# A change to a kernel

A Trainium2 kernel in Tile. Each change is traced through the code before it is run; then its result is given, and at the end why.

## The inputs

From the reference program:

~~~python
D_MODEL = 1024
BATCH = 1
SEQ = 256
DEPTH = 2
RET_HEADS = 4
RET_DK = 64
RET_DV = 128
RET_CHUNK = 128
ROPE_BASE = 10000.0
POOL_GROUPS = 4
POOL_DIM = 128
POOL_WINDOWS = (2, 4, 8, 16)
GDN_HEADS = 4
GDN_DK = 128
GDN_DV = 128
GDN_CONV = 4
GDN_CHUNK = 64
BRANCH_W = 512
N_BRANCH = 3
MOE_GROUPS = 4
MOE_EXPERTS_PER_GROUP = 4
MOE_TOP_K = 2
MOE_HIDDEN = 512
N_EXPERTS = MOE_GROUPS * MOE_EXPERTS_PER_GROUP
DEEPNORM_ALPHA = (2 * DEPTH) ** 0.25
DEEPNORM_BETA = (8 * DEPTH) ** -0.25
LN_EPS = 1e-5
RMS_EPS = 1e-6
IN_SIZES = (RET_HEADS * RET_DK, RET_HEADS * RET_DK, RET_HEADS * RET_DV, RET_HEADS * RET_DV,
            POOL_GROUPS * POOL_DIM,
            GDN_HEADS * GDN_DK, GDN_HEADS * GDN_DK, GDN_HEADS * GDN_DV, GDN_HEADS * GDN_DV,
            GDN_HEADS, GDN_HEADS,
            N_BRANCH * D_MODEL)
IN_COLS = sum(IN_SIZES)
kernel_name = "hybrid_retention_pool_gdn_hiermoe_deepnorm"
~~~

The reference program's inputs, by name, type and shape:

~~~text
x: float32 [1, 256, 1024]
w_in: float32 [2, 1024, 7176]
pool_w: float32 [2, 4, 128, 128]
pool_scale: float32 [2, 512]
conv_w: float32 [2, 4, 1536]
A_log: float32 [2, 4]
dt_bias: float32 [2, 4]
gdn_norm_w: float32 [2, 128]
w_branch: float32 [2, 3, 512, 1024]
w_out: float32 [2, 1024, 1024]
ln1_g: float32 [2, 1024]
ln1_b: float32 [2, 1024]
router_coarse_w: float32 [2, 1024, 4]
router_coarse_b: float32 [2, 4]
router_fine_w: float32 [2, 1024, 16]
router_fine_b: float32 [2, 16]
w_gate: float32 [2, 16, 1024, 512]
w_up: float32 [2, 16, 1024, 512]
w_down: float32 [2, 16, 512, 1024]
ln2_g: float32 [2, 1024]
ln2_b: float32 [2, 1024]
~~~

## The kernel

This version passes the check below. Parts that the changes do not touch are left out, as marked.

~~~python
import math
from contextlib import ExitStack
import numpy as np
import concourse.bass as bass
import concourse.tile as tile
from concourse import mybir
from concourse._compat import with_exitstack
F32 = mybir.dt.float32
F32R = mybir.dt.float32r
I32 = mybir.dt.int32
BF16 = mybir.dt.bfloat16
AF = mybir.ActivationFunctionType
ALU = mybir.AluOpType
AX = mybir.AxisListType
ET = mybir.EngineType
PSUM = bass.MemoryType.PSUM
P = 128
T = 256
D = 1024
DEPTH = 2
ALPHA = (2 * DEPTH) ** 0.25
LN_EPS = 1e-5
RMS_EPS = 1e-6
WINDOWS = (2, 4, 8, 16)
SLOTS = 32
NE = 16
BIG = 1e30
REST = 9
WIDE = P + SLOTS
COL = {"rqk": 0, "rv": 512, "rg": 1024, "pu": 1536, "gq": 2048, "gk": 2560, "gv": 3072, "gz": 3584,
       "ba": 4096, "gate": 4104}
GROUPS = (0, 2, 1, 3)
CONST = {}
CONST_W = 0
for _n, _w in (("ident", P), ("sel8", 8), ("selr", 20), ("sel4", 4), ("iota", P), ("before", 80),
               ("quad", 4), ("mhalf", 16)):
    CONST[_n] = (CONST_W, _w)
    CONST_W += _w
FIRST_W = CONST["iota"][0]
# ... lines 40 to 47 left out
def make_consts():
    c = np.zeros((P, CONST_W), np.float32)
    def put(name, a):
        o, w = CONST[name]
        c[:, o:o + w] = np.asarray(a, np.float64).reshape(P, w)
    j = np.arange(P)[:, None]
    i = np.arange(P)[None, :]
    causal = (j <= i) & (j // 64 == i // 64)
    put("ident", np.eye(P))
    put("lt", causal)
    put("maskd", np.where(causal, 0.0, -BIG))
# ... lines 59 to 66 left out
    for w in WINDOWS:
        cnt = np.minimum(t + 1, w)
        band.append(((t - j >= 0) & (t - j < w)) / cnt - (t == j))
    band2 = [((i - j >= 0) & (i - j < w)) / w - (i == j) for w in WINDOWS]
    put("band", np.concatenate([np.concatenate(band, 1), np.concatenate(band2, 1)], 1))
# ... lines 72 to 87 left out
def trunk(ctx: ExitStack, tc: tile.TileContext, x, w_in, pool_w, pool_scale, conv_w, A_log, dt_bias, gdn_norm_w,
# ... lines 89 to 92 left out
    cpool = ctx.enter_context(tc.tile_pool(name="cpool", bufs=1))
    pool = ctx.enter_context(tc.tile_pool(name="pool", bufs=1))
    pa = ctx.enter_context(tc.tile_pool(name="pa", bufs=4, space=PSUM))
    pt = ctx.enter_context(tc.tile_pool(name="pt", bufs=3, space=PSUM))
    pg_ = ctx.enter_context(tc.tile_pool(name="pg", bufs=1, space=PSUM))
    uid = [0]
    def mk(shape, tag, dt=F32, bufs=1, pool_=None):
        uid[0] += 1
        return (pool_ or pool).tile(shape, dt, tag=tag, name=f"{tag}_{uid[0]}", bufs=bufs)
    def ps_a():
        return mk([P, 512], "a", bufs=4, pool_=pa)
    turn = [0]
    def ps_t():
        turn[0] += 1
        if turn[0] % 4 == 0:
            return mk([P, 512], "g", bufs=1, pool_=pg_)
        return mk([P, 512], "t", bufs=3, pool_=pt)
    def ps4():
        return ps_t().rearrange("p (h i) -> p h i", h=4)
    def ps2():
        return ps_t().rearrange("p (h i) -> p h i", h=2)
    def page(tag, dt=F32, bufs=1, n=1024):
        return mk([P, n], tag, dt, bufs)
    def h4(t):
        return t.rearrange("p (h i) -> p h i", h=4)
    def bh4(t):
        return t.rearrange("p (b h i) -> p b h i", b=2, h=4)
    def dump(name, ap):
        if name in dbg:
            nc.gpsimd.dma_start(dbg[name], ap)
    def small(tag, shape, dt=F32, bufs=1):
        return mk(shape, "s_" + tag, dt, bufs)
    xt = cpool.tile([P, 2, D], F32, name="xt")
    cst = cpool.tile([P, DENSE_0], F32, name="cst")
    R = [mk([P, 2048], f"R{i}") for i in range(5)]
    lead = [R[0].rearrange("p (a b) -> p a b", a=4)]
    for b in range(2):
        nc.sync.dma_start(xt[:, b, :], x[0, b * P:(b + 1) * P, :])
        if b == 0:
            nc.sync.dma_start(cst[:, 0:FIRST_W], consts[:, 0:FIRST_W])
# ... lines 133 to 138 left out
    def nxt(slots):
        slots.append(slots.pop(0))
        return slots[-1]
    def slots(dt):
        return [mk([P, 2048], n, dt) for n in ("X1", "X2", "W0", "W1")]
    def C(name):
        o, w = CONST[name]
        if o < DENSE_0:
            return cst[:, o:o + w]
        if o < DENSE_1:
            return Mb[8][:, o - DENSE_0:o - DENSE_0 + w]
        return Mb[9][:, o - DENSE_1:o - DENSE_1 + w]
    ident, lt, maskd, tri, ones = C("ident"), C("lt"), C("maskd"), C("tri"), C("ones")
    sel8, selr, sel4 = C("sel8"), C("selr"), C("sel4")
    mlev = C("mlev").rearrange("p (l i) -> p l i", l=2)
# ... lines 154 to 159 left out
    chan = cpool.tile([P, 104], F32, name="chan")
    trib = cpool.tile([P, P], BF16, name="trib")
    onesb = cpool.tile([P, P], BF16, name="onesb")
    def load_prep():
        nc.sync.dma_start(cst[:, FIRST_W:], consts[:, FIRST_W:DENSE_0])
        prep = page("zs", bufs=2, n=512)
        nc.sync.dma_start(prep[0:96, 0:P], conv_w.rearrange("l i (c p) -> (l i c) p", p=P))
        nc.sync.dma_start(prep[96:104, 0:P], pool_scale.rearrange("l (g p) -> (l g) p", p=P))
        pch = ps_t()
        nc.vector.memset(onesb, 1.0)
        nc.tensor.transpose(pch[:, 0:104], prep[0:104, 0:P], ident[0:104, 0:104])
        nc.vector.tensor_copy(chan, pch[:, 0:104])
    ring = R[1:] + R[:1]
    def pieces(src, cond=None, slot=None):
        r = slot
        if r is None:
            r = ring.pop(0)
            ring.append(r)
        views, parts, at = [], [], 0
        for piece in r if type(r) is tuple else (r,):
            k = piece.shape[1] * src.shape[1] // 2048
            views.append(piece.rearrange("p (a b) -> p a b", a=k))
            parts.append(src[:, at:at + k, :])
            at += k
        def issue():
            for v, part in zip(views, parts):
                nc.sync.dma_start(v, part, **({} if cond is None else {"cond": cond}))
        return views, issue
    def unit(src):
        views, issue = pieces(src)
        issue()
        return views[0]
    def kp(ap2):
        return ap2.rearrange("(k p) c -> p k c", p=P)
    last_pow, last_eps = [None], [None]
    def rstd_of(src_var, n, eps, tag, tag_v=None):
        ve = small(tag_v or tag + "v", [P, n])
        last_eps[0] = nc.vector.tensor_scalar_add(ve, src_var, eps)
        r = small(tag, [P, n])
        last_pow[0] = nc.gpsimd.tensor_tensor(r, ve, C("mhalf")[:, 0:n], op=ALU.pow)
        return r
    def moments(b, halves):
        st = small("lnst", [P, 2, 6], bufs=2)
        mv = small("lnmv", [P, 2], bufs=2)
        for c in range(2):
            nc.vector.bn_stats(st[:, c, :], halves[c])
        nc.vector.bn_aggr(mv, st)
        return mv, rstd_of(mv[:, 1:2], 1, LN_EPS, *(("w1", "e2") if b else ("lnr", "lnrv")))
    def normalize(b, halves, mv, r, g_bc, b_bc, on_dve=(0, 1)):
        if len(on_dve) < 2:
            nmr = small("nmr", [P, 1])
            nc.gpsimd.tensor_scalar(nmr, r, mv[:, 0:1], -1.0, op0=ALU.mult, op1=ALU.mult)
            s = slice(512, 1024)
            nc.scalar.activation(xt[:, b, s], halves[1], AF.Identity, bias=nmr, scale=r)
            nc.gpsimd.tensor_mul(xt[:, b, s], xt[:, b, s], g_bc[:, s])
            nc.gpsimd.tensor_add(xt[:, b, s], xt[:, b, s], b_bc[:, s])
        for c in on_dve:
            s = slice(512 * c, 512 * c + 512)
            nc.vector.scalar_tensor_tensor(xt[:, b, s], halves[c], mv[:, 0:1], g_bc[:, s], op0=ALU.subtract, op1=ALU.mult)
        for c in on_dve:
            s = slice(512 * c, 512 * c + 512)
            nc.vector.scalar_tensor_tensor(xt[:, b, s], xt[:, b, s], r, b_bc[:, s], op0=ALU.mult, op1=ALU.add)
    def bcast(t, src, n):
        nc.gpsimd.dma_start(t[:, 0:n], src.to_broadcast([P, n]))
        return t[:, 0:n]
    def transpose_rows(src, b, evac):
        s = src.rearrange("p (k c) -> p k c", k=8)
        for q in range(2):
            p = ps4()
            for j in range(4):
                done = nc.tensor.transpose(p[:, j, :], s[:, 4 * q + j, :], ident)
            evac(p, slice(4 * q, 4 * q + 4), slice(b * P, (b + 1) * P))
        return done
    def split_evac(hi, lo):
        def f(p, ks, ts_):
            nc.scalar.copy(hi[:, ks, ts_], p)
            nc.vector.tensor_sub(lo[:, ks, ts_], p, hi[:, ks, ts_])
        return f
    def split_w(src, n=None):
        wh = nxt(whs)
        wl = nxt(wls)
        h, lo = (wh, wl) if n is None else (w.rearrange("p (k n) -> p k n", n=n) for w in (wh, wl))
        nc.scalar.copy(h, src)
        nc.vector.tensor_sub(lo, src, h)
        return wh, wl
    def mm3(acc, hi, lo, wh, wl, first, last):
        nc.tensor.matmul(acc, hi, wh, start=first, stop=False)
        nc.tensor.matmul(acc, lo, wh, start=False, stop=False)
        nc.tensor.matmul(acc, hi, wl, start=False, stop=last)
    def mh(t):
        return t[:, None, :].to_broadcast([P, 4, P])
    def flat(v):
        return v.rearrange("p a b -> p (a b)")
    tbs = [slice(0, P), slice(P, T)]
    for l in range(DEPTH):
        X1, X2, W0, W1 = slots(F32R)
        whs[:] = [W0[:, 0:1024], W0[:, 1024:2048], mk([P, 1024], "W2", F32R)]
        wls[:] = [W1[:, 0:1024], W1[:, 1024:2048]]
        xh, xl = (t.rearrange("p (k t) -> p k t", k=8) for t in (X1, X2))
        for b in range(2):
            transpose_rows(xt[:, b, :], b, split_evac(xh, xl))
        def proj(c0):
            acc = [ps_a(), ps_a()]
            for hf in range(2):
                u = lead.pop() if lead else unit(kp(w_in[l])[:, 4 * hf:4 * hf + 4, c0:c0 + 512])
                for q in range(2):
                    wh, wl = split_w(flat(u[:, 2 * q:2 * q + 2, :]))
                    for kk in range(2):
                        k = 4 * hf + 2 * q + kk
                        s = slice(kk * 512, kk * 512 + 512)
                        for b in range(2):
                            mm3(acc[b], xh[:, k, tbs[b]], xl[:, k, tbs[b]], wh[:, s], wl[:, s], k == 0, k == 7)
            return acc
        def gdn_conv(which, ci, cv):
            acc = proj(COL[which])
            tok = nxt(toks).rearrange("p (b c) -> p b c", b=2)
            for b in range(2):
                nc.scalar.copy(tok[:, b, :], acc[b])
            if l == 0 and ci == 1:
                load_prep()
            if ci == 2:
                nc.sync.dma_start(Mb[8][:, 0:DENSE_1 - DENSE_0], consts[:, DENSE_0:DENSE_1])
                nc.sync.dma_start(Mb[9][:, 0:CONST_W - DENSE_1], consts[:, DENSE_1:CONST_W])
            for hp in range(2):
                p = ps2()
                for hh in range(2):
                    h = 2 * hp + hh
                    for b in range(2):
                        nc.tensor.transpose(p[:, hh, tbs[b]], tok[:, b, h * P:(h + 1) * P], ident)
                for hh in range(2):
                    h = 2 * hp + hh
                    def w(i):
                        c = l * 48 + i * 12 + ci * 4 + h
                        return chan[:, c:c + 1]
                    nc.scalar.activation(cv[:, h, :], p[:, hh, :], AF.Identity, scale=w(3))
                    for s in (1, 2, 3):
                        nc.vector.scalar_tensor_tensor(cv[:, h, s:], p[:, hh, 0:T - s], w(3 - s), cv[:, h, s:],
                                                       op0=ALU.mult, op1=ALU.add)
            nc.scalar.activation(flat(cv), flat(cv), AF.Silu)
            return cv
        K = gdn_conv("gk", 1, h4(Mb[0][:, 0:1024]))
        Q = gdn_conv("gq", 0, h4(Mb[0][:, 1024:2048]))
        V = gdn_conv("gv", 2, h4(Mb[5][:, 0:1024]))
        def sm(tag, shape=None):
            return small(tag, shape or [P, 2, 4])
        wba = sm("wsm", [P, 8, 32])
        nc.vector.memset(wba, 0.0)
        nc.gpsimd.dma_start(wba[:, :, 0:8], kp(w_in[l])[:, :, COL["ba"]:COL["ba"] + 8])
        p = ps_t()
        for i in range(2):
            for xp, src in enumerate((xh, xl)):
                for j in range(4):
                    k = 4 * i + j
                    nc.tensor.matmul(p[32 * j:32 * j + 32, 0:T], wba[:, k, :], src[:, k, :].bitcast(F32),
                                     start=i == 0 and xp == 0, stop=i == 1 and xp == 1, tile_position=(0, 32 * j))
        part = page("t2", bufs=2, n=512)
        nc.scalar.copy(part[:, 0:T], p[:, 0:T])
        pba = ps_t()[:, 0:16].rearrange("p (b c) -> p b c", b=2)
        for b in range(2):
            nc.tensor.matmul(pba[:, b, :], part[:, tbs[b]], sel8, start=True, stop=True)
        wr = small("wsm", [P, 8, 32])
        nc.vector.memset(wr, 0.0)
        nc.gpsimd.dma_start(wr[:, :, 0:4], kp(rc_w[l]))
        nc.gpsimd.dma_start(wr[:, :, 4:20], kp(rf_w[l]))
        ea = bcast(sm("ea", [P, 4]), A_log[l:l + 1, :], 4)
        dtb = bcast(sm("dtb", [P, 4]), dt_bias[l:l + 1, :], 4)
        def bc2(t):
            return t[:, None, :].to_broadcast([P, 2, 4])
        beta, xa, nx, ex, sp, z2, g = (sm(n) for n in ("beta", "xa", "nx", "ex", "sp", "z2", "g"))
        nc.scalar.activation(ea, ea, AF.Exp)
        nc.scalar.activation(beta, pba[:, :, 0:4], AF.Exp, scale=-1.0)
        nc.vector.tensor_scalar_add(beta, beta, 1.0)
        nc.vector.reciprocal(beta, beta)
        nc.vector.tensor_tensor(xa, pba[:, :, 4:8], bc2(dtb), op=ALU.add)
        nc.vector.scalar_tensor_tensor(nx, xa, -1.0, xa, op0=ALU.mult, op1=ALU.min)
        nc.scalar.activation(ex, nx, AF.Exp)
        nc.vector.tensor_scalar_add(nx, ex, 2.0)
# ... lines 337 to 340 left out
        for c in (13, 11, 9, 7, 5, 3):
            nc.vector.scalar_tensor_tensor(sp, sp, 1.0 / c, z2, op0=ALU.add, op1=ALU.mult)
        nc.vector.scalar_tensor_tensor(sp, sp, 1.0, ex, op0=ALU.add, op1=ALU.mult)
        nc.vector.tensor_scalar_max(xa, xa, 0.0)
        nc.vector.scalar_tensor_tensor(sp, sp, 2.0, xa, op0=ALU.mult, op1=ALU.add)
        nc.vector.scalar_tensor_tensor(g, sp, -1.0, bc2(ea), op0=ALU.mult, op1=ALU.mult)
        p = ps_t()
        for s, src in ((0, K), (1, Q)):
            sq = page(f"mix{s}").rearrange("p (h t) -> p h t", h=4)
            nc.scalar.activation(flat(sq), flat(src), AF.Square)
            for hp in range(2):
                j = 2 * s + hp
# ... lines 353 to 365 left out
        rr = sm("rr", [P, 2, 2, 4])
        nc.gpsimd.tensor_tensor(rr.rearrange("p s b h -> p (s b h)"), rv_.rearrange("p s b q g -> p (s b q g)"),
                                C("mhalf"), op=ALU.pow)
        brk, rqs = sm("brk"), sm("rqs")
        nc.vector.tensor_mul(brk, beta, rr[:, 0])
        nc.vector.tensor_scalar_mul(rqs, rr[:, 1], P ** -0.5)
        U, E = bh4(Mb[1][:, 0:1024]), bh4(Mb[1][:, 1024:2048])
# ... lines 373 to 380 left out
        for b in range(2):
            gb = ps4()
            for h in range(4):
                nc.tensor.transpose(gb[:, h, :], gp[:, b, h:h + 1].to_broadcast([P, P]), ident)
            nc.scalar.activation(E[:, b], gb, AF.Exp)
            nc.vector.tensor_sub(skd[0:64, b, :], gb[0:64, :, 63], gp[0:64, b, :])
            nc.vector.tensor_sub(skd[64:128, b, :], gb[64:128, :, 127], gp[64:128, b, :])
            for h in range(4):
                nc.vector.scalar_tensor_tensor(Dm[:, b, h, :], gb[:, h, :], gp[:, b, h:h + 1], maskd,
                                               op0=ALU.subtract, op1=ALU.min)
            nc.scalar.activation(Dm[:, b], Dm[:, b], AF.Exp)
            nc.gpsimd.tensor_mul(Dm[:, b], Dm[:, b], rr[:, 0, b, :, None].to_broadcast([P, 4, P]))
        nc.scalar.activation(egp, gp, AF.Exp)
        nc.scalar.activation(skd, skd, AF.Exp)
        nc.vector.tensor_mul(skd, skd, rr[:, 0])
        nc.vector.tensor_mul(skb, brk, egp)
        for b in range(2):
# ... lines 398 to 403 left out
            for h in range(4):
                nc.tensor.transpose(p[:, h, :], brk[:, b, h:h + 1].to_broadcast([P, P]), ident)
            nc.vector.tensor_tensor(Dm[:, b], p, Dm[:, b], op=ALU.mult)
            p = ps4()
            for h in range(4):
                nc.tensor.matmul(p[:, h, :], K[:, h, tb], K[:, h, tb], start=True, stop=True)
            nc.vector.tensor_mul(U[:, b], p, Dm[:, b])
        for b in range(2):
            tb = tbs[b]
            p = ps4()
            for h in range(4):
                nc.tensor.transpose(p[:, h, :], K[:, h, tb], ident)
            for h in range(4):
                nc.scalar.activation(kbe[:, b, h, :], p[:, h, :], AF.Identity, scale=skb[:, b, h:h + 1])
                nc.vector.tensor_scalar_mul(kdec[:, b, h, :], p[:, h, :], skd[:, b, h:h + 1])
            p = ps4()
            for h in range(4):
                nc.tensor.transpose(p[:, h, :], V[:, h, tb], ident)
            for h in range(4):
                nc.scalar.activation(vb[:, b, h, :], p[:, h, :], AF.Identity, scale=beta[:, b, h:h + 1])
            nc.gpsimd.tensor_mul(Q[:, :, tb], Q[:, :, tb], E[:, b])
        blk = C("blk")
        if l == 0:
# ... lines 427 to 430 left out
        for q in range(4):
            r = slice(32 * q, 32 * q + 32)
            nc.scalar.activation(Ud[r], Uu[r, :, 32 * q:32 * q + 16], AF.Identity, scale=blk[r, 2 * q:2 * q + 1])
            nc.vector.scalar_tensor_tensor(Ud[r], Uu[r, :, 32 * q + 16:32 * q + 32], blk[r, 2 * q + 1:2 * q + 2],
# ... lines 435 to 469 left out
        WT = bh4(Mb[0][:, 0:1024])
        UU = U
# ... lines 472 to 481 left out
        GO = bh4(Mb[5][:, 0:1024])
        oss = sm("oss")
        for b in range(2):
            po = ps4()
            vn = h4(page("ul", bufs=2, n=512))
            for c in range(2):
# ... lines 488 to 490 left out
                if zero:
                    vsrc = UU[:, 0]
                else:
                    p = ps4()
                    for h in range(4):
# ... lines 496 to 507 left out
                if zero:
                    nc.vector.tensor_copy(Sst, p)
                else:
                    last = 64 * c + 63
                    for h in range(4):
                        nc.vector.scalar_tensor_tensor(Sst[:, h, :], Sst[:, h, :], E[:, b, h, last:last + 1],
                                                       p[:, h, :], op0=ALU.mult, op1=ALU.add)
            junk = page("t2", bufs=2, n=512)
            for h in range(4):
                nc.scalar.activation(GO[:, b, h, :], po[:, h, :], AF.Identity, scale=rqs[:, b, h:h + 1])
                nc.scalar.activation(junk[:, 0:P], GO[:, b, h, :], AF.Square, accum_out=oss[:, b, h:h + 1])
        mixed = [None, None]
        def new_y():
            return mk([P, 4, T], "yh", F32R), mk([P, 4, T], "yl", F32R)
        def lift(r, yh, yl):
            first = mixed[0] is None
            if first:
                mixed[:] = [page(f"mix{b}") for b in range(2)]
            gates = [nxt(toks) for b in range(2)]
            for half in range(2):
# ... lines 528 to 532 left out
            for half in range(2):
                s = slice(half * 512, half * 512 + 512)
                ws = [split_w(u[:, :, s], 512) for u in us]
                order = [(k, b) for k in range(2) for b in range(2)] + [(k, b) for b in range(2) for k in (2, 3)]
                for k, b in order:
                    wh, wl = ws[k // 2]
                    c = slice(k % 2 * 512, k % 2 * 512 + 512)
                    mm3(acc[b][half], yh[:, k, tbs[b]], yl[:, k, tbs[b]], wh[:, c], wl[:, c], k == 0, k == 3)
                for b in range(2):
                    if first:
                        nc.vector.tensor_tensor(mixed[b][:, s], acc[b][half], gates[b][:, s], op=ALU.mult)
                    else:
                        nc.vector.tensor_tensor(gates[b][:, s], acc[b][half], gates[b][:, s], op=ALU.mult)
                        done = (nc.gpsimd if r == 0 else nc.vector).tensor_add(mixed[b][:, s], mixed[b][:, s],
                                                                               gates[b][:, s])
            return None if first else done
        def transpose_y(src, b, yh, yl):
            p = ps4()
            for h in range(4):
                nc.tensor.transpose(p[:, h, :], src[:, h, :], ident)
            nc.scalar.copy(yh[:, :, tbs[b]], p)
            nc.vector.tensor_sub(yl[:, :, tbs[b]], p, yh[:, :, tbs[b]])
# ... lines 555 to 564 left out
        for b in range(2):
            src = rtok[:, b, :].rearrange("p (h s f) -> p h s f", h=8, s=2)
            dst = rot[:, b, :].rearrange("p (h s f) -> p h s f", h=8, s=2)
            xc = page("t2", bufs=2, n=512).rearrange("p (h s f) -> p h s f", h=8, s=2)
            xs = page("t2", bufs=2, n=512).rearrange("p (h s f) -> p h s f", h=8, s=2)
            nc.gpsimd.tensor_mul(xc, src, cosb[:, b, None, None, :].to_broadcast([P, 8, 2, 32]))
            (nc.vector if b else nc.gpsimd).tensor_mul(xs, src, sinb[:, b, None, None, :].to_broadcast([P, 8, 2, 32]))
            nc.vector.tensor_sub(dst[:, :, 0, :], xc[:, :, 0, :], xs[:, :, 1, :])
            nc.vector.tensor_add(dst[:, :, 1, :], xs[:, :, 0, :], xc[:, :, 1, :])
            p = ps4()
            for j in range(4):
                nc.tensor.transpose(p[:, j, :], rot[:, b, j * P:(j + 1) * P], ident)
            nc.scalar.copy(qkT[:, :, tbs[b]], p)
        nc.vector.tensor_scalar_mul(oss, oss, 1.0 / P)
        orr = rstd_of(oss.rearrange("p b h -> p (b h)"), 8, RMS_EPS, "orr")
        orr = orr.rearrange("p (b h) -> p b h", b=2)
        dump(f"gdn_o{l}", GO)
        sc0 = Mb[7][:, 1024:2048].rearrange("p (h t) -> p h t", h=4)
        sc1 = h4(page("t2", bufs=2, n=512))
        for hh in range(2):
            r = slice(64 * hh, 64 * hh + 64)
            p = ps2()
            p1 = ps_t()[:, 0:T].rearrange("p (h i) -> p h i", h=2)
# ... lines 588 to 594 left out
        for b in range(2):
# ... lines 596 to 601 left out
            for h in range(4):
                nc.vector.bn_stats(rst[:, 4 * b + h, :], ro[:, b, h, :])
                nc.vector.bn_aggr(rmv[:, 4 * b + h, :], rst[:, 4 * b + h, :])
        rrs = rstd_of(rmv[:, :, 1], 8, LN_EPS, "rrs")
        acc = proj(COL["rg"])
        sg = bh4(Mb[6][:, 1024:2048])
# ... lines 608 to 613 left out
        pw = h4(Mb[5][:, 1536:2048])
        nc.gpsimd.dma_start(pw, pool_w[l].rearrange("g c d -> c g d"))
        pT = sc0
        yh, yl = new_y()
        for q in range(2):
            p = ps2()
            for gg in range(2):
                gi = 2 * q + gg
                gs = slice(gi * P, (gi + 1) * P)
                nc.tensor.matmul(p[:, gg, 0:P], pu[:, 0, gs], band0[:, gi, 0:P], start=True, stop=True)
                nc.tensor.matmul(p[:, gg, P:T], pu[:, 0, gs], band0[:, gi, P:T], start=True, stop=False)
                nc.tensor.matmul(p[:, gg, P:T], pu[:, 1, gs], band1[:, gi, :], start=False, stop=True)
            nc.scalar.copy(pT[:, 2 * q:2 * q + 2, :], p)
            p = ps2()
            for gg in range(2):
                gi = 2 * q + gg
                nc.tensor.matmul(p[:, gg, :], pw[:, gi, :], pT[:, gi, :], start=True, stop=True)
            for gg in range(2):
                gi = 2 * q + gg
                psc = chan[:, 96 + 4 * l + gi:97 + 4 * l + gi]
                nc.scalar.activation(yh[:, gi, :], p[:, gg, :], AF.Identity, scale=psc)
                nc.vector.scalar_tensor_tensor(yl[:, gi, :], p[:, gg, :], psc, yh[:, gi, :],
                                               op0=ALU.mult, op1=ALU.subtract)
        for b in range(2):
            for h in range(4):
                nc.vector.tensor_scalar(ro[:, b, h, :], ro[:, b, h, :], rmv[:, 4 * b + h, 0:1],
                                        rrs[:, 4 * b + h:4 * b + h + 1], op0=ALU.subtract, op1=ALU.mult)
            nc.gpsimd.tensor_mul(ro[:, b], ro[:, b], sg[:, b])
        dump(f"ret{l}", ro)
        lift(1, yh, yl)
        yh, yl = new_y()
        for b in range(2):
            transpose_y(ro[:, b], b, yh, yl)
        lift(0, yh, yl)
        acc = proj(COL["gz"])
        nwb = bcast(sm("row", [P, P]), gdn_norm_w[l:l + 1, :], P)
        nwz = Dm
        for b in range(2):
            nc.scalar.activation(nwz[:, b], h4(acc[b]), AF.Silu)
            nc.gpsimd.tensor_mul(nwz[:, b], nwz[:, b], mh(nwb))
            for h in range(4):
                nc.vector.scalar_tensor_tensor(GO[:, b, h, :], GO[:, b, h, :], orr[:, b, h:h + 1], nwz[:, b, h, :],
                                               op0=ALU.mult, op1=ALU.mult)
        yh, yl = new_y()
        for b in range(2):
            transpose_y(GO[:, b], b, yh, yl)
        lifted = lift(2, yh, yl)
        for b in range(2):
            dump(f"mixed{l}_{b}", mixed[b])
        mxh, mxl = xh, xl
        for b in range(2):
            transpose_rows(mixed[b], b, split_evac(mxh, mxl))
        lng = bcast(nxt(toks), ln1_g[l:l + 1, :], D)
        lnb = bcast(nxt(toks), ln1_b[l:l + 1, :], D)
        acc = [[ps_a(), ps_a()], [ps_a(), ps_a()]]
        sides = [slice(0, 512), slice(512, 1024)]
        def mix(k, b, half, w):
            s = sides[half]
            mm3(acc[b][half], mxh[:, k, tbs[b]], mxl[:, k, tbs[b]], w[0][:, s], w[1][:, s], k == 0, k == 7)
        ws = []
        for u4 in range(4):
            u = unit(kp(w_out[l])[:, 2 * u4:2 * u4 + 2, :])
            if u4 == 2:
                whs.append(mk([P, 1024], "yh", F32R))
                wls += [mk([P, 1024], t, F32R) for t in ("yl", "mix1")]
            for kk in range(2):
                with tc.issue_after(lifted.ins):
                    ws.append(split_w(u[:, kk, :]))
            if u4 < 2:
                for k in (2 * u4, 2 * u4 + 1):
                    for b in range(2):
                        for half in range(2):
                            mix(k, b, half, ws[k])
        for k in range(4, 8):
            for half in range(2):
                mix(k, 0, half, ws[k])
        for half in range(2):
            for k in range(4, 8):
                mix(k, 1, half, ws[k])
        for b in range(2):
            for half in range(2):
                s = sides[half]
                nc.vector.scalar_tensor_tensor(xt[:, b, s], xt[:, b, s], ALPHA, acc[b][half], op0=ALU.mult, op1=ALU.add)
            halves = [xt[:, b, s] for s in sides]
            normalize(b, halves, *moments(b, halves), lng, lnb, (0, 1) if b else (0,))
        dump(f"x1_{l}", xt)
        acc = [[ps_a(), ps_a()], [ps_a(), ps_a()]]
        aid = small("row", [P, P])
        nc.gpsimd.tensor_scalar_mul(aid, ident, ALPHA)
        def start_acc(b, half, after=None):
            with tc.issue_after(after.ins) if after else ExitStack():
                nc.tensor.matmul(acc[b][half], aid, xt[:, b, half * 512:half * 512 + 512], start=True, stop=False)
        rbn, rb = small("rbn", [P, 20]), small("rb", [P, 20])
        nc.gpsimd.dma_start(rbn[:, 0:4], rc_b[l:l + 1, :].to_broadcast([P, 4]))
        nc.gpsimd.dma_start(rbn[:, 4:20], rf_b[l:l + 1, :].to_broadcast([P, 16]))
        for at, g in enumerate(GROUPS):
            nc.gpsimd.tensor_copy(rb[:, at:at + 1], rbn[:, g:g + 1])
            nc.gpsimd.tensor_copy(rb[:, 4 + 4 * at:8 + 4 * at], rbn[:, 4 + 4 * g:8 + 4 * g])
        X1, X2, W0, W1 = slots(F32)
        xT = X1.rearrange("p (k t) -> p k t", k=8)
        def ev32(p, ks, ts_):
            nc.scalar.copy(xT[:, ks, ts_], p)
        logits, part = mk([P, 512], "g", bufs=1, pool_=pg_), page("zs", bufs=2, n=512)
        plg = logits[:, T:T + 40].rearrange("p (b c) -> p b c", b=2)
        for b in range(2):
            turn[0] = 0
            turned_b = transpose_rows(xt[:, b, :], b, ev32)
            if b == 0:
                start_acc(0, 0, turned_b)
            for i in range(2):
                for j in range(4):
                    k = 4 * i + j
                    scored = nc.tensor.matmul(logits[32 * j:32 * j + 32, tbs[b]], wr[:, k, :], xT[:, k, tbs[b]],
                                              start=i == 0, stop=i == 1, tile_position=(0, 32 * j))
            start_acc(0, 1, scored) if b else None
            nc.vector.tensor_copy(part[:, tbs[b]], logits[:, tbs[b]])
            routed = nc.tensor.matmul(plg[:, b, :], part[:, tbs[b]], selr, start=True, stop=True)
        lg = small("lg", [P, 2, 20])
        nc.vector.tensor_tensor(lg, plg, rb[:, None, :].to_broadcast([P, 2, 20]), op=ALU.add)
        start_acc(1, 0, routed)
        def b4(t):
            return t[:, :, None].to_broadcast([P, 2, 4])
        lg5 = lg.rearrange("p b (g e) -> p (b g) e", g=5)
        other = lg5[:, :, None, :].to_broadcast([P, 10, 4, 4])
        own = lg5[:, :, :, None].to_broadcast([P, 10, 4, 4])
        ge, gt = (page("ul", bufs=2, n=160).rearrange("p (b x) -> p b x", b=2) for _ in range(2))
        beat = small("beat", [P, 2, 5, 4])
        nc.vector.tensor_tensor(ge.rearrange("p b (g e o) -> p (b g) e o", g=5, e=4), other, own, op=ALU.is_ge)
        nc.vector.tensor_tensor(gt.rearrange("p b (g e o) -> p (b g) e o", g=5, e=4), other, own, op=ALU.is_gt)
        nc.vector.tensor_tensor(ge, ge, C("before")[:, None, :].to_broadcast([P, 2, 80]), op=ALU.mult)
        nc.vector.tensor_tensor(ge, ge, gt, op=ALU.max)
        nc.vector.tensor_reduce(beat.rearrange("p b g e -> p (b g e)"),
                                ge.rearrange("p b (x o) -> p (b x) o", o=4), axis=AX.X, op=ALU.add)
        ohg = small("ohg", [P, 2, 4])
        nc.vector.tensor_scalar(ohg, beat[:, :, 0, :], 0.0, None, op0=ALU.is_equal)
        fine = beat[:, :, 1:5, :]
        og = ohg[:, :, :, None].to_broadcast([P, 2, 4, 4])
        sel = small("sel", [P, 2, 4, 4], BF16)
        for b in range(2):
            nc.vector.scalar_tensor_tensor(sel[:, b].rearrange("p e g -> p g e"), fine[:, b], 1.5, og[:, b],
                                           op0=ALU.is_lt, op1=ALU.mult)
        sel = sel.rearrange("p b e g -> p (b e g)")
        pp = ps_t()[:, 0:48]
        nc.tensor.matmul(pp[:, 0:32], trib, sel, start=True, stop=False)
        nc.tensor.matmul(pp[:, 16:32], onesb, sel[:, 0:16], start=False, stop=True)
        nc.tensor.matmul(pp[:, 32:48], onesb, sel[:, 0:16], start=True, stop=False)
        counted = nc.tensor.matmul(pp[:, 32:48], onesb, sel[:, 16:32], start=False, stop=True)
        start_acc(1, 1, counted)
        pos = small("pos", [P, 2, 16])
        nc.vector.scalar_tensor_tensor(pos.rearrange("p b e -> p (b e)"), pp[:, 0:32], 1.0, sel, op0=ALU.add, op1=ALU.mult)
        base, own_pos = small("rrv", [P, 16]), small("rst", [P, 2, 16])
        nc.vector.tensor_scalar(base, pp[:, 32:48], float(SLOTS), float(P), op0=ALU.is_gt, op1=ALU.mult)
        nc.vector.tensor_tensor(own_pos, pos, base[:, None, :].to_broadcast([P, 2, 16]), op=ALU.subtract)
        G2 = page("t2", bufs=2, n=512).rearrange("p (i b e s) -> p i b e s", i=2, b=2, e=4)
        gT2 = mk([P, 2, T], "t2", F32R, 2)
        def quad_slots(q):
            G = G2[:, q % 2]
            if q == 0:
                for b in range(2):
                    nc.vector.tensor_tensor(G[:, b], own_pos[:, b, 0:4, None].to_broadcast([P, 4, SLOTS]),
                                            iota[:, None, 0:SLOTS].to_broadcast([P, 4, SLOTS]), op=ALU.is_equal)
            else:
                for b in range(2):
                    for e in range(4):
                        nc.gpsimd.tensor_scalar(G[:, b, e, :], iota[:, 0:SLOTS], own_pos[:, b, 4 * q + e:4 * q + e + 1], None,
                                                op0=ALU.is_equal)
            return [G[:, b].rearrange("p e s -> p (e s)") for b in range(2)]
        xks = [xt[:, b, :].rearrange("p (k c) -> p k c", k=8) for b in range(2)]
        xgs = [X1[:, 1024 * i:1024 * i + 1024].rearrange("p (k s) -> p k s", k=8) for i in range(2)]
        def gather(dst, picks, ks, turns, p, at=None):
            at = ks[0] if at is None else at
            width = dst.shape[2]
            view = p[:, 0:len(ks) * width].rearrange("p (k s) -> p k s", s=width)
            for i, k in enumerate(ks):
                for b in range(2):
                    done = nc.tensor.matmul(view[:, i, :], xks[b][:, k, :], picks[b], start=b == 0, stop=b == 1)
            if turns % 2:
                nc.vector.tensor_copy(dst[:, at:at + len(ks), :], view)
            else:
                nc.scalar.copy(dst[:, at:at + len(ks), :], view)
            return done
        Gq = quad_slots(0)
        cnt = small("cnt", [P, 16], I32)
        nc.vector.tensor_copy(cnt, pp[:, 32:48])
        for i in range(2):
            done = gather(xgs[0], Gq, [2 * i, 2 * i + 1], i, ps_t())
        plan, kind, top = small("rmv", [P, 16], I32), small("rr", [P, 16]), small("nmr", [P, 1])
        nc.vector.tensor_scalar(kind, pp[:, 32:48], 0.0, None, op0=ALU.is_gt)
        for at in (SLOTS, P):
            nc.vector.scalar_tensor_tensor(kind, pp[:, 32:48], float(at), kind, op0=ALU.is_gt, op1=ALU.add)
        nc.vector.tensor_copy(plan, kind)
        nc.vector.tensor_reduce(top, pp[:, 32:48], axis=AX.X, op=ALU.max)
        topi = small("topi", [P, 1], I32)
        nc.vector.tensor_copy(topi, top)
        scratch = page("zs", bufs=2, n=512)[:, 0:128]
        oh1, oh2, dif = (scratch[:, 32 * i:32 * i + 32].rearrange("p (b g e) -> p b g e", b=2, g=4)
                         for i in range(3))
        mx, ce, pg = small("mx", [P, 2]), small("ce", [P, 2, 4]), small("pg", [P, 2])
        e2, w1 = small("e2", [P, 2]), small("w1", [P, 2])
        for b in range(2):
            nc.vector.scalar_tensor_tensor(oh1[:, b], fine[:, b], 0.0, og[:, b], op0=ALU.is_equal, op1=ALU.mult)
            nc.vector.scalar_tensor_tensor(oh2[:, b], fine[:, b], 1.0, og[:, b], op0=ALU.is_equal, op1=ALU.mult)
        nc.vector.tensor_reduce(mx, lg[:, :, 0:4], axis=AX.X, op=ALU.max)
        nc.vector.tensor_sub(dif, oh2, oh1)
        nc.vector.tensor_sub(ce, lg[:, :, 0:4], b4(mx))
        nc.vector.tensor_mul(dif, dif, lg[:, :, 4:20].rearrange("p b (g e) -> p b g e", g=4))
        nc.scalar.activation(ce, ce, AF.Exp)
        nc.vector.tensor_reduce(e2, dif.rearrange("p b g e -> p b (g e)"), axis=AX.X, op=ALU.add)
        nc.vector.tensor_reduce(pg, ce, axis=AX.X, op=ALU.add)
        nc.scalar.activation(e2, e2, AF.Exp)
        ahead = small("brk", [P, 2])
        nc.scalar.activation(ahead, e2, AF.Silu)
        nc.vector.reciprocal(pg, pg)
        nc.vector.tensor_scalar_add(w1, e2, 1.0)
        nc.vector.reciprocal(w1, w1)
        nc.vector.tensor_mul(w1, w1, pg)
        nc.vector.tensor_mul(e2, e2, w1)
        comb = small("comb", [P, 2, 4, 4])
        for b in range(2):
            nc.vector.tensor_scalar_mul(oh1[:, b], oh1[:, b], w1[:, b:b + 1])
        for b in range(2):
            nc.vector.scalar_tensor_tensor(comb[:, b].rearrange("p e g -> p g e"), oh2[:, b], e2[:, b:b + 1], oh1[:, b],
                                           op0=ALU.mult, op1=ALU.add)
        comb = comb.rearrange("p b e g -> p b (e g)")
        dump(f"comb{l}", comb)
        spv = nc.values_load_multi_w_load_instructions(cnt[0:1, :], engines=[ET.SP], min_val=0, max_val=T)[1]
        dense_ring = list(ring)
        halves = (page("mix0"), mk([P, 1024], "W2"))
        ring[:] = [Mb[i] for i in (0, 1, 2, 3, 4, 8, 7, 9, 6, 5)] + ring + [halves, W0, W1, X2, T16]
        held = len(ring)
        units = []
        def weights(e, j):
            we_ = GROUPS[e % 4] * 4 + e // 4
            if j < 4:
                return kp((w_up if j % 2 else w_gate)[l, we_])[:, 4 * (j // 2):4 * (j // 2) + 4, :]
            return kp(w_down[l, we_])[:, 2 * (j - 4):2 * (j - 4) + 2, :]
        def expert_unit(i):
            e, j = divmod(i, 6)
            views, issue = pieces(weights(e, j), spv[e] > 0 if i >= held else None)
            units.append([v[:, k, :] for v in views for k in range(v.shape[1])])
            return issue
        def fetch(upto):
            while len(units) < min(upto, 6 * NE):
                expert_unit(len(units))()
        hh, hoT = (page("ul", bufs=2, n=512) for _ in range(2))
        y = page("yh")
        gg = small("wsm", [P, 2, P])
        with tc.issue_after(last_pow[0].ins):
            nc.gpsimd.memset(hh, 0.0)
            nc.gpsimd.memset(y, 0.0)
        turn[0] = 0
        gu_0, bank_t, bank_c, gu_1 = (ps_t() for _ in range(4))
        gus = [gu_1, gu_0]
        def weigh(h, r, src, w):
            nc.scalar.activation(h, src, AF.Identity, scale=w)
            nc.vector.scalar_tensor_tensor(r, src, w, h, op0=ALU.mult, op1=ALU.subtract)
        def picks(eng, e, start=0.0):
            for b in range(2):
                last = eng.tensor_scalar(gg[:, b, :], iota, start, pos[:, b, e:e + 1], op0=ALU.add, op1=ALU.is_equal)
            return last
        xo = [page("zs", bufs=2, n=512).rearrange("p (k s) -> p k s", k=4) for _ in range(2)]
        goT, wo = small("goT", [P, T], F32R), small("wo", [P, 1])
        def overflow(e, u, own, other):
            for i, p in enumerate((other, bank_c)):
# ... lines 878 to 883 left out
            for b in range(2):
                nc.tensor.transpose(bank_t[:, tbs[b]], gg[:, b, :], ident)
            for b in range(2):
                nc.tensor.matmul(bank_t[:, T:T + 1], gg[:, b, :], comb[:, b, e:e + 1], start=b == 0, stop=b == 1)
# ... lines 888 to 902 left out
        def gate_up(e):
            xg = xgs[e // 4 % 2]
            es = slice(e % 4 * SLOTS, (e % 4 + 1) * SLOTS)
            p = gus[e % 2]
            for k in range(8):
                for j in range(4):
                    c = (j % 2) * 256
                    nc.tensor.matmul(p[32 * j:32 * j + 32, 0:256], xg[:, k, es],
                                     units[6 * e + j // 2 + 2 * (k // 4)][k % 4][:, c:c + 256], start=k == 0, stop=k == 7,
                                     tile_position=(0, 32 * j))
            nc.scalar.activation(hh[64:128, 0:256], p[0:64, 0:256], AF.Silu)
            nc.vector.tensor_mul(hh[64:128, 256:512], hh[64:128, 0:256], p[64:128, 0:256])
        def turned(bank):
            p = bank[:, 0:128].rearrange("p (c s) -> p c s", c=2)
            for c in range(2):
                done = nc.tensor.transpose(p[:, c, :], hh[64:128, 256 + c * P:256 + (c + 1) * P], ident[64:128, 64:128])
            hT = small("hT", [P, 2, 2, SLOTS])
            nc.vector.tensor_copy(hT, p.rearrange("p c (f s) -> p f c s", f=2))
            return hT, done
# ... lines 922 to 935 left out
        def slot_rows(G, q):
            p = bank_c
            for b in range(2):
                nc.tensor.transpose(p[:, tbs[b]], G[b], ident)
            for b in range(2):
                nc.tensor.matmul(p[:, T:T + 4], G[b], comb[:, b, 4 * q:4 * q + 4], start=b == 0, stop=b == 1)
            nc.scalar.copy(gT2[:, q % 2], p[:, 0:T])
            nc.vector.tensor_tensor(w4, p[:, T:T + 4], C("quad"), op=ALU.mult)
            nc.vector.tensor_reduce(wqs[q % 2], w4, axis=AX.X, op=ALU.add)
        def weighed(q):
            for half in range(2):
                s = slice(half * 512, half * 512 + 512)
                weigh(hi[:, s], lo[:, s], y[:, s], wqs[q % 2])
        def scatter(q):
            for half in range(2):
                s = slice(half * 512, half * 512 + 512)
                for yy in (hi, lo):
                    for b in range(2):
                        nc.tensor.matmul(acc[b][half], gT2[:, q % 2, tbs[b]], yy[:, s], start=False, stop=False)
# ... lines 955 to 960 left out
        def load(ap, engines=deciders):
            return nc.values_load_multi_w_load_instructions(
                ap, engines=engines, min_val=0, max_val=T,
                skip_runtime_bounds_check_because="a count of tokens, at most T")[1]
        def again(e, own, other):
            u = []
            for j in range(6):
                views, issue = pieces(weights(e, j), slot=ring[j])
                issue()
                u.append([v[:, k, :] for v in views for k in range(v.shape[1])])
            picks(nc.vector, e, float(WIDE))
            overflow(e, u, own, other)
# ... lines 973 to 1039 left out
_INS = ["x", "w_in", "pool_w", "pool_scale", "conv_w", "A_log", "dt_bias", "gdn_norm_w", "w_branch", "w_out",
        "ln1_g", "ln1_b", "router_coarse_w", "router_coarse_b", "router_fine_w", "router_fine_b",
        "w_gate", "w_up", "w_down", "ln2_g", "ln2_b"]
_OUTS = [((1, T, D), "float32")]
def kernel(**inputs):
# ... lines 1045 to 1049 left out
    for name in _INS + ["consts"]:
        a = np.ascontiguousarray(inputs[name])
        arrays[f"in_{name}_dram"] = a
        args.append(nc.dram_tensor(f"in_{name}_dram", a.shape, mybir.dt.from_np(a.dtype), kind="ExternalInput").ap())
    for i, (shape, dtype) in enumerate(_OUTS):
        dt = mybir.dt.from_np(np.dtype(dtype))
        args.append(nc.dram_tensor(f"out_{i}_dram", shape, dt, kind="ExternalOutput").ap())
# ... lines 1057 to 1061 left out
~~~

## The check

Each version is built for the chip and then run in the instruction-level simulator with its race detector on. The run must end, and the outputs must be finite and agree with the reference within bounds. A version can fail by a data race, a semaphore race, a deadlock, NaN or inf, wrong values, a read of memory that it has not written, or a refusal by the build. The simulator fills memory that was never written with NaN and refuses most reads of bytes that still belong to an earlier tile. Tile gives a tile its slot at its first write; tiles of one tag take their slots in the order in which the code first writes them, while other ready work may be reordered; a deadlock over slots is found when the kernel is built.

## Change 1, to the kernel above

~~~diff
--- before.py
+++ after.py
@@ -204,30 +204,35 @@
         for c in range(2):
             nc.vector.bn_stats(st[:, c, :], halves[c])
         nc.vector.bn_aggr(mv, st)
-        return mv, rstd_of(mv[:, 1:2], 1, LN_EPS, *(("w1", "e2") if b else ("lnr", "lnrv")))
+        r = small("w1" if b else "lnr", [P, 1])
+        last_eps[0] = last_pow[0] = nc.gpsimd.tensor_scalar(r, mv[:, 1:2], LN_EPS, -0.5, op0=ALU.add, op1=ALU.pow)
+        return mv, r
     def normalize(b, halves, mv, r, g_bc, b_bc, on_dve=(0, 1)):
         if len(on_dve) < 2:
             nmr = small("nmr", [P, 1])
             nc.gpsimd.tensor_scalar(nmr, r, mv[:, 0:1], -1.0, op0=ALU.mult, op1=ALU.mult)
-            s = slice(512, 1024)
-            nc.scalar.activation(xt[:, b, s], halves[1], AF.Identity, bias=nmr, scale=r)
+            s = slice(640, 1024)
+            nc.scalar.activation(xt[:, b, s], halves[1][:, 128:512], AF.Identity, bias=nmr, scale=r)
             nc.gpsimd.tensor_mul(xt[:, b, s], xt[:, b, s], g_bc[:, s])
             nc.gpsimd.tensor_add(xt[:, b, s], xt[:, b, s], b_bc[:, s])
-        for c in on_dve:
-            s = slice(512 * c, 512 * c + 512)
-            nc.vector.scalar_tensor_tensor(xt[:, b, s], halves[c], mv[:, 0:1], g_bc[:, s], op0=ALU.subtract, op1=ALU.mult)
-        for c in on_dve:
-            s = slice(512 * c, 512 * c + 512)
+        parts = [(slice(512 * c, 512 * c + 512), halves[c]) for c in on_dve]
+        if len(on_dve) < 2:
+            parts.append((slice(512, 640), halves[1][:, 0:128]))
+        for s, src in parts:
+            nc.vector.scalar_tensor_tensor(xt[:, b, s], src, mv[:, 0:1], g_bc[:, s], op0=ALU.subtract, op1=ALU.mult)
+        for s, src in parts:
             nc.vector.scalar_tensor_tensor(xt[:, b, s], xt[:, b, s], r, b_bc[:, s], op0=ALU.mult, op1=ALU.add)
     def bcast(t, src, n):
         nc.gpsimd.dma_start(t[:, 0:n], src.to_broadcast([P, n]))
         return t[:, 0:n]
-    def transpose_rows(src, b, evac):
+    def transpose_rows(src, b, evac, after=None):
         s = src.rearrange("p (k c) -> p k c", k=8)
         for q in range(2):
             p = ps4()
-            for j in range(4):
-                done = nc.tensor.transpose(p[:, j, :], s[:, 4 * q + j, :], ident)
+            with tc.issue_after(after.ins) if after else ExitStack():
+                for j in range(4):
+                    done = nc.tensor.transpose(p[:, j, :], s[:, 4 * q + j, :], ident)
+            after = done
             evac(p, slice(4 * q, 4 * q + 4), slice(b * P, (b + 1) * P))
         return done
     def split_evac(hi, lo):
@@ -256,8 +261,9 @@
         whs[:] = [W0[:, 0:1024], W0[:, 1024:2048], mk([P, 1024], "W2", F32R)]
         wls[:] = [W1[:, 0:1024], W1[:, 1024:2048]]
         xh, xl = (t.rearrange("p (k t) -> p k t", k=8) for t in (X1, X2))
-        for b in range(2):
-            transpose_rows(xt[:, b, :], b, split_evac(xh, xl))
+        done = None
+        for b in range(2):
+            done = transpose_rows(xt[:, b, :], b, split_evac(xh, xl), done)
         def proj(c0):
             acc = [ps_a(), ps_a()]
             for hf in range(2):
@@ -661,8 +667,9 @@
         for b in range(2):
             dump(f"mixed{l}_{b}", mixed[b])
         mxh, mxl = xh, xl
-        for b in range(2):
-            transpose_rows(mixed[b], b, split_evac(mxh, mxl))
+        done = None
+        for b in range(2):
+            done = transpose_rows(mixed[b], b, split_evac(mxh, mxl), done)
         lng = bcast(nxt(toks), ln1_g[l:l + 1, :], D)
         lnb = bcast(nxt(toks), ln1_b[l:l + 1, :], D)
         acc = [[ps_a(), ps_a()], [ps_a(), ps_a()]]
@@ -715,9 +722,10 @@
             nc.scalar.copy(xT[:, ks, ts_], p)
         logits, part = mk([P, 512], "g", bufs=1, pool_=pg_), page("zs", bufs=2, n=512)
         plg = logits[:, T:T + 40].rearrange("p (b c) -> p b c", b=2)
+        turned_b = None
         for b in range(2):
             turn[0] = 0
-            turned_b = transpose_rows(xt[:, b, :], b, ev32)
+            turned_b = transpose_rows(xt[:, b, :], b, ev32, turned_b)
             if b == 0:
                 start_acc(0, 0, turned_b)
             for i in range(2):
~~~

### Trace

1. The hunks in order.
 - `moments`: the pair `rstd_of` (VectorE add, GpSimd `tensor_tensor` pow) becomes one GpSimd `tensor_scalar` add/pow. It writes tag `s_w1` or `s_lnr`; `s_e2` and `s_lnrv` lose that writer, and `last_eps` becomes a GpSimd instruction.
 - `normalize`: the ScalarE/GpSimd share of half 1 shrinks from 512:1024 to 640:1024, and VectorE gets 512:640.
 - `transpose_rows`: a new `after` argument and issue edges between TensorE groups; tags `t`/`g` are untouched.
 - Layer start, mixed and router loops: `done` or `turned_b` is threaded through the two values of b.

2. The new operation computes `(mv[:, 1:2] + LN_EPS) ** -0.5`. The old path was `tensor_scalar_add(ve, src_var, eps)` then `tensor_tensor(r, ve, C("mhalf")[:, 0:n], op=ALU.pow)`. The values match if `mhalf` holds -0.5. Its contents are in left-out lines, but its use after a variance plus eps fits only a reciprocal root. Input and output are [P, 1] fp32 in SBUF, and no PSUM operand reaches GpSimd.

3. Is `tensor_scalar` with add then pow legal on GpSimd? Printed lines issue `nc.gpsimd.tensor_scalar` with two ops (`mult`, `mult` for `nmr`; `add`, `is_equal` in `picks`) and immediates (`-1.0`, `start`). They also issue GpSimd `ALU.pow` through `tensor_tensor`. So the instruction form and the ALU op each occur on that engine, but not together. The Trainium skill does not say whether this pairing is refused. It stays a small residual risk of a build refusal.

4. Who writes `mv` before the new read? `nc.vector.bn_aggr(mv, st)` comes first in the same call, so Tile tracks a VectorE-to-GpSimd read-after-write. `mv` has bufs=2, one per b. For b=0, `nmr` reads `r` on GpSimd after the write of `r`; both span the same partitions, and the dependency is also tracked. VectorE reads `r` in the second `scalar_tensor_tensor`, again a tracked cross-engine dependency.

5. Tags. `s_w1` is taken as [P, 1] here and later as `small("w1", [P, 2])`; the slot is sized to the larger. The first `w1` has its last read in `normalize` for b=1, traced before the later `w1` is written. `s_e2` is first taken later in the layer by `small("e2", [P, 2])`, and nothing printed reads the dropped value. `s_lnrv` shrinks the space, so no sum is needed.

6. `last_pow` is used in `with tc.issue_after(last_pow[0].ins)` around `nc.gpsimd.memset(hh, 0.0)` and `memset(y, 0.0)`. It held a GpSimd instruction before and holds one now, traced earlier, so the edges point backward in trace order as before.

7. `last_eps` has no printed reader. If a left-out line puts it in `issue_after`, the edge would bind only GpSimd instructions instead of VectorE ones. That changes preference in order, while data dependencies remain tracked by Tile. The use itself is not visible and is not guessed at.

8. `normalize` by columns, for the printed call with b=0, `on_dve=(0,)`. ScalarE: destination `xt[:, 0, 640:1024]`, 384 columns; source `halves[1][:, 128:512]`, 384 columns, being xt columns 640:1024. Scale and bias are `r` and `-r*mean`, so the result is (x-mean)*r; GpSimd then multiplies by `g_bc[:, 640:1024]` and adds `b_bc[:, 640:1024]`. VectorE: `parts` is (0:512, `halves[0]`) and (512:640, `halves[1][:, 0:128]`), which is xt 512:640. The three ranges tile 0:1024 with no gap and no overlap.

9. Could an in-place write overtake a needed read? Each range is read and written in place by the same instruction at equal addresses. `bn_stats` reads all 1024 columns before; the ScalarE write to 640:1024 waits for `r`, which depends on `bn_aggr`. For b=1, `on_dve=(0, 1)` gives two parts of 512 and the length test is false, so nothing is appended and behaviour equals the old loops.

10. If left-out LN2 code passes PSUM halves with a one-element `on_dve`, ScalarE would read columns 128:512 of a bank while VectorE reads 0:128 of it. The Trainium skill's PSUM page says even read against read by two engines in one bank and quadrant collides. Both accesses would be of one tile, though, and Tile serializes same-bank accesses by two engines within a tensor. That closes the collision under Tile.

11. `transpose_rows` by hand for layer start: b=0, `after=None`, so q=0 enters `ExitStack()` and issues four transposes. `after = done` is the fourth transpose, so q=1 issues its four behind it. `done` returned goes to b=1 q=0, then q=1. All are TensorE instructions and the edge is NoSync on the same engine. Operand legality is unchanged. The form `tc.issue_after(after.ins) if after else ExitStack()` is already in `start_acc` with a transpose result, so `.ins` and truth testing hold.

12. Can the edges close a cycle with slots? Every edge runs from a later-traced transpose to an earlier-traced one. Bank slots `t` (3) and `g` (1) are first written in code order, and q=0's bank is freed by its own `evac`, which needs nothing from q=1. For the second b, xt or `mixed[1]` producers do not read the transposes of b=0. In the router, `start_acc(0, 0, turned_b)` and the `logits` matmuls of b=0 are traced between, and depend only on b=0 data. b=1's transposes await b=0's last transpose, which awaits `normalize` of b=0. No wait runs back, so there is no cycle.

13. The router resets `turn[0] = 0` per b, so two `ps4` calls use turns 1 and 2 and never the `g` slot held by `logits`. The diff leaves that. `turned_b = None` precedes its first use.

14. Names: `done` in `lift`, `gather`, `turned` and `transpose_rows` is assigned inside each, hence local. The new trunk-level `done` is set to None before each loop, and `lifted` is a separate name. `down` is left out, so its names cannot be checked.

15. Weighing. No printed fault survives. The riskiest new access is the fused add/pow on GpSimd, supported by existing GpSimd `tensor_scalar` and `ALU.pow` uses; behind it stands the unseen use of `last_eps`. The in-place column split closes on `slice(512, 640)` meeting `slice(640, 1024)`. The forecast is a pass, with a build refusal the likeliest alternative.

Verdict before the run: it passes the check (chance of passing: 80 in 100).

### Result

The version was refused by the build.

~~~text
AssertionError: tensor_scalar on nc.gpsimd: op0=add and op1=pow must each be one of bypass, add, subtract, mult, max, min, is_equal, is_gt, is_ge, is_le, is_lt, the Pool engine's TENSOR_SCALAR op set (neuron-cc: NCC_IXCG966 "Instruction engine check failed (Pool)"; a bit-vector op pair is a Vector-engine-only form there, NCC_IBIR766). not_equal and the bit-vector ops run on nc.vector.tensor_scalar; divide, pow, mod and abs_max on neither engine's tensor_scalar
  line 1066, in kernel: trunk(tc, *args)
  line 705, in trunk: normalize(b, halves, *moments(b, halves), lng, lnb, (0, 1) if b else (0,))
  line 208, in moments: last_eps[0] = last_pow[0] = nc.gpsimd.tensor_scalar(r, mv[:, 1:2], LN_EPS, -0.5, op0=ALU.add, op1=ALU.pow)
~~~

## Trying a fix

The build refuses the `nc.gpsimd.tensor_scalar` in `moments`, reached from the `normalize` call. Its `op0=ALU.add` is in the listed set; its `op1=ALU.pow` is not. The message allows `pow` on neither engine's `tensor_scalar`, so the pairing doubted in step 3 is not the point, and moving the instruction to VectorE would not help. The change set this off by fusing the add and the power. The old `rstd_of` took the power with GpSimd's `tensor_tensor` against `C("mhalf")`, a form that the passing version builds. A repair can supply that form for the power while the add stays on GpSimd and no extra tile returns. Two instructions can share `r`: the add writes it and the power rewrites it. No other printed `tensor_scalar` uses `pow`.

~~~diff
--- before.py
+++ after.py
@@ -206,5 +206,6 @@
         nc.vector.bn_aggr(mv, st)
         r = small("w1" if b else "lnr", [P, 1])
-        last_eps[0] = last_pow[0] = nc.gpsimd.tensor_scalar(r, mv[:, 1:2], LN_EPS, -0.5, op0=ALU.add, op1=ALU.pow)
+        last_eps[0] = nc.gpsimd.tensor_scalar(r, mv[:, 1:2], LN_EPS, None, op0=ALU.add)
+        last_pow[0] = nc.gpsimd.tensor_tensor(r, r, C("mhalf")[:, 0:1], op=ALU.pow)
         return mv, r
     def normalize(b, halves, mv, r, g_bc, b_bc, on_dve=(0, 1)):
~~~

The add is in the permitted set, and the power returns to the form of the passing version, so the refusal should go. The in-place [P, 1] power reads and writes equal addresses on equal partitions, and Tile tracks its dependence on the add. No space is added. What remains is a left-out use of `last_eps`, now a GpSimd instruction, and anything in the column split or the transpose edges that the early refusal hid. Both look sound, so a pass is likely. Chance of passing: 85 in 100.

The patched version passed the check.

The run confirms that an `add` alone in GpSimd's `tensor_scalar` and a `tensor_tensor` power written in place pass the check; it tested the tag changes, column split and issue edges only together, and the patched version was not run on a chip. The patch cures the fault for the check. It gives up only the fusion into one instruction. Calling `rstd_of` again in `moments` is another place to mend, at the price of the VectorE add.

## Why change 1 failed

The deciding rule is the message's own: an op set belongs to one instruction on one engine, and the build tests each op of the pair while the kernel is traced, before any scheduling. Before the change, `rstd_of` kept these lines inside the rule, because its power was a `tensor_tensor` with a tensor operand as the exponent.

On a chip. The build refuses this version, so no program exists and nothing reaches a chip.

The trace in hindsight. Step 3 asked the right question and weighed it wrongly. It took `nc.gpsimd.tensor_scalar` with `mult`/`mult` or `add`/`is_equal`, and `ALU.pow` in `tensor_tensor`, as evidence that each half was legal, and left "this pairing" as a small residual risk. It also counts `picks` as a printed GpSimd call, but `picks` takes its engine as `eng`, and the only printed call passes `nc.vector`. A power accepted in `tensor_tensor` says nothing of `tensor_scalar`.

The printed code held a hint. `rstd_of` splits the add from the power, and both it and the `rr` computation pass a `C("mhalf")` tensor as the exponent where an immediate -0.5 would be simpler. Every GpSimd `tensor_scalar` printed in the kernel before the change uses only `mult` or `is_equal`. That is a pattern, not proof; the set itself is stated only in the message.

Step 15 did name this call as the riskiest access and a refusal as the likeliest alternative, yet still forecast a pass. The steps on values, tags, columns and transpose edges agree with the patched version, which keeps all of those parts. It also keeps `last_eps` on a GpSimd instruction, so the unseen use that step 7 left open did not fail the check. The trace named no second fault, and the run showed none.

To carry over. When a change puts an ALU op into another kind of instruction or onto another engine, check the op against the set for that instruction on that engine. By the message, `pow` is outside the set of `tensor_scalar` on GpSimd and on VectorE alike, though GpSimd's `tensor_tensor` takes it.
